# A change to a kernel

A Trainium2 kernel in Tile for eight cores. Each change is traced through the code before it is run; then its result is given, and at the end why.

## The inputs

From the reference program:

~~~python
D_MODEL = 1024
BATCH = 1
SEQ = 512
DEPTH = 1
PLE_DIM = 256
D_MIX = D_MODEL
HEAD_DIM = 64
RMS_EPS = 1e-6
CONV_W = D_MIX // 4
CONV_K = 3
NSA_HEADS = 6
NSA_KV_HEADS = 2
NSA_GROUP = NSA_HEADS // NSA_KV_HEADS
NSA_W = NSA_HEADS * HEAD_DIM
NSA_KV_W = NSA_KV_HEADS * HEAD_DIM
CMP_BLOCK = 32
CMP_STRIDE = 16
SLC_BLOCK = 64
SLC_TOPK = 16
WIN = 512
Q_BLOCK = 128
FORCE_SCORE = 1e4
DIL_PAIRS = ((128, 1), (512, 4), (2048, 16))
DIL_HEADS_PER_PAIR = 2
DIL_HEADS = DIL_HEADS_PER_PAIR * len(DIL_PAIRS)
DIL_W = DIL_HEADS * HEAD_DIM
DIL_BLOCK = 128
IN_SIZES = ((CONV_W,) * 4
            + (NSA_W,) + (NSA_KV_W,) * 6
            + (NSA_HEADS * 3, NSA_W)
            + (DIL_W,) * 4)
D_IN = sum(IN_SIZES)
kernel_name = "hymba_conv_nsa_dilated_hybrid"
_drawn_inputs = setup_float32
def setup_float32(seed: int = 0) -> dict:
    key = jax.random.key(0)
    ks = jax.random.split(key, 13)
    f32 = jnp.float32
    x = jax.random.normal(ks[0], (BATCH, SEQ, D_MODEL), f32)
    p = jax.random.normal(ks[1], (DEPTH, BATCH, SEQ, PLE_DIM), f32)
    norm_mix = 1.0 + 0.05 * jax.random.normal(ks[2], (DEPTH, D_MODEL), f32)
    w_in = jax.random.normal(ks[3], (DEPTH, D_MODEL, D_IN), f32) * D_MODEL ** -0.5
    conv_w = jax.random.normal(ks[4], (DEPTH, CONV_K, CONV_W), f32) * CONV_K ** -0.5
    conv_b = 0.02 * jax.random.normal(ks[5], (DEPTH, CONV_W), f32)
    cmp_pe = 0.5 * jax.random.normal(ks[6], (DEPTH, 2, CMP_BLOCK, HEAD_DIM), f32)
    cmp_w1 = jax.random.normal(ks[7], (DEPTH, 2, CMP_BLOCK * HEAD_DIM, HEAD_DIM), f32) * (CMP_BLOCK * HEAD_DIM) ** -0.5
    cmp_w2 = jax.random.normal(ks[8], (DEPTH, 2, HEAD_DIM, HEAD_DIM), f32) * HEAD_DIM ** -0.5
    w_out = jax.random.normal(ks[9], (DEPTH, D_MIX, D_MODEL), f32) * D_MIX ** -0.5
    w_ple_gate = jax.random.normal(ks[10], (DEPTH, D_MODEL, D_MODEL), f32) * D_MODEL ** -0.5
    w_ple_proj = jax.random.normal(ks[11], (DEPTH, PLE_DIM, D_MODEL), f32) * PLE_DIM ** -0.5
    norm_final = 1.0 + 0.05 * jax.random.normal(ks[12], (D_MODEL,), f32)
    return {"x": x, "p": p, "norm_mix": norm_mix, "w_in": w_in, "conv_w": conv_w,
            "conv_b": conv_b, "cmp_pe": cmp_pe, "cmp_w1": cmp_w1, "cmp_w2": cmp_w2,
            "w_out": w_out, "w_ple_gate": w_ple_gate, "w_ple_proj": w_ple_proj,
            "norm_final": norm_final}
def setup_float32(seed=0):
    import zlib
    import numpy as np
    out = dict(_drawn_inputs(seed))
    spreads = {}
    factors = {'conv_b': 8.0}
    for name, (base, spread) in spreads.items():
        noise = np.random.default_rng([zlib.crc32(name.encode()), seed]).standard_normal(out[name].shape)
        drawn = base * np.exp(spread * noise) if base else spread * noise
        out[name] = __import__('jax').numpy.asarray(drawn.astype(out[name].dtype))
    for name, factor in factors.items():
        out[name] = (out[name] * factor).astype(out[name].dtype)
    return out
def setup_inputs():
    return {k: jnp.asarray(v).astype(jnp.bfloat16) for k, v in setup_float32(0).items()}
~~~

## The kernel

This version passes the check below. Parts that the changes do not touch are left out, as marked.

~~~python
import ml_dtypes
import numpy as np
from concourse import mybir, bass
from concourse.libnrt import ArmIdentity
from concourse.kernels.custom_comms.operand import get_peer_info
BF = mybir.dt.bfloat16
F32 = mybir.dt.float32
I32 = mybir.dt.int32
AF = mybir.ActivationFunctionType
OP = mybir.AluOpType
AX = mybir.AxisListType
ET = mybir.EngineType
NEG = -1.0e30
ENGS = {ET.PE, ET.Activation, ET.DVE, ET.Pool}
EPS = 1e-6
GRP = [list(range(8))]
C_AB, C_AC, C_AH, C_AZ = 0, 256, 512, 768
C_NQ, C_KC, C_VC = 1024, 1408, 1536
C_KV = 1664
C_G, C_NZ = 2176, 2194
C_DQ, C_DK, C_DV, C_DZ = 2578, 2962, 3346, 3730
def input_shard_spec():
    return {"p": (None, None, ("core_a", "core_b", "hbm"), None)}
class Ctx:
    pass
def bc_mid(ap, n):
    return ap.unsqueeze(1).to_broadcast([ap.shape[0], n] + list(ap.shape[1:]))
def bc_last(ap, n):
    return ap.unsqueeze(len(ap.shape)).to_broadcast(list(ap.shape) + [n])
def silu_rows(c, pool, ps, rs, out, rows=slice(0, 128), nm="z"):
    nc = c.nc
    zh = pool.tile([128, 512], F32, name="zh", tag="zh", bufs=2)
    th = pool.tile([128, 512], F32, name="th", tag="th", bufs=2)
    nc.vector.scalar_tensor_tensor(zh[rows], ps, 0.5, rs, op0=OP.mult, op1=OP.mult)
    nc.scalar.activation(th[rows], zh[rows], AF.Tanh)
    if len(out.shape) == 3:
        v = lambda t: t[rows].rearrange("p (s t) -> p s t", s=8)
        nc.vector.scalar_tensor_tensor(out, v(th), 1.0, v(zh), op0=OP.add, op1=OP.mult)
    else:
        nc.vector.scalar_tensor_tensor(out, th[rows], 1.0, zh[rows], op0=OP.add, op1=OP.mult)
def proj_fm(c, psum, w, c0, m):
    nc = c.nc
    ps = psum.tile([128, 512], F32, name="pp", tag="pp", bufs=4)
    for k in range(8):
        nc.tensor.matmul(ps[0:m], lhsT=w[:, k, c0:c0 + m], rhs=c.xgv[:, k, :], start=(k == 0), stop=(k == 7))
    return ps
def warm(c, psum, n, tag="T"):
    if n:
        wu = psum.tile([128, 256], F32, name="wu", tag=tag, bufs=2)
        for i in range(n):
            c.nc.tensor.matmul(wu[:], lhsT=c.ones[:], rhs=c.ones2[:], start=True, stop=True)
def prep(c, psum, pool, krows, w):
    nc = c.nc
    if krows is not None:
        c.ksc = pool.tile([128, 1], F32, name="ksc")
        nc.vector.memset(c.ksc[:], 1.0)
        nc.vector.memset(c.ksc[krows], 0.125)
    gp = psum.tile([128, 16], BF, name="gp", tag="T", bufs=2)
    nc.tensor.transpose(gp[:], c.gr[:], c.ident[0:16, 0:16])
    nc.vector.tensor_copy(c.g16[:], gp[:, 0:8])
    ss = psum.tile([128, 512], F32, name="ss", tag="pp", bufs=4)
    pp = psum.tile([128, 512], F32, name="pp", tag="pp", bufs=4)
    def xg(t0, t1):
        sl = slice(8 * t0, 8 * t1)
        nc.vector.tensor_tensor(c.xg[:, sl].rearrange("p (t k) -> p t k", k=8), c.xT[:, sl].rearrange("p (t k) -> p t k", k=8),
                                bc_mid(c.g16[:], t1 - t0), op=OP.mult)
    def sumsq(t0, t1):
        for k in range(8):
            nc.tensor.matmul(ss[:, t0:t1], lhsT=c.ones[:], rhs=c.sqv[:, k, t0:t1], start=(k == 0), stop=(k == 7))
    def proj(t0, t1):
        for k in range(8):
            nc.tensor.matmul(pp[:, t0:t1], lhsT=w[:, k, :], rhs=c.xgv[:, k, t0:t1], start=(k == 0), stop=(k == 7))
# ... lines 73 to 83 left out
    c.rs = pool.tile([128, 512], F32, name="rs")
    ln = pool.tile([128, 512], F32, name="ln")
    nc.scalar.activation(ln[:], ss[:], AF.Ln, scale=1.0 / 1024.0, bias=c.eps[:])
    nc.scalar.activation(c.rs[:], ln[:], AF.Exp, scale=-0.5)
    nc.scalar.preload_act_table_set("exp_and_others")
    return pp
def prep_pool(c, pool, part=None):
    nc = c.nc
    if part in (None, 0):
        rsb = pool.tile([1, 512], BF, name="rsb")
        nc.gpsimd.tensor_copy(rsb[:], c.rs[0:1])
        c.rsb = rsb
        for n in range(8):
            nc.gpsimd.tensor_scalar(c.gfd[:, n], c.ident[:], c.gf32[:, n:n + 1], None, op0=OP.mult)
        nc.gpsimd.memset(c.F_in[:], 0.0)
    if part in (None, 1):
        nc.gpsimd.tensor_copy(c.xown[:], c.xTv[:, :, 64 * c.S:64 * c.S + 64])
def send(c, i):
    src, dst = ((c.K_out, c.K_in), (c.Z_out, c.Z_in), (c.E_out, c.E_in))[i]
    src = c.xT[:, 0:2048].rearrange("p (s f) -> p s f", s=8) if i == 1 and c.S < 6 else src[:]
    pat = {"rearrange": "R p S f -> S p R f"} if i else {"repeat": "R p f -> S p R f"}
    c.inc = getattr(c, "inc", {})
    c.inc[i] = c.cc.remote_dma_broadcast_einops(dst[:], src, remote_sem=c.cc.sems[i], **pat)
def recv(c, i):
    c.cc.wait_inc(c.cc.sems[i], c.inc[i], acquire=[(c.K_in, c.Z_in, c.E_in)[i][:]])
def rstd_tok(c, psum, pool, perms):
    nc = c.nc
    n = len(perms)
    pt = psum.tile([128, 16], F32, name="rt", tag="O", bufs=2)
    for i, sl in enumerate(perms):
        nc.tensor.matmul(pt[:, i:i + 1], lhsT=c.rsb[0:1, sl], rhs=c.ones[0:1, 0:1], start=True, stop=True)
    rsT = pool.tile([128, n], F32, name="rsT")
    nc.vector.tensor_copy(rsT[:], pt[:, 0:n])
    return rsT
def s2_prefetch(c, part, eng=None):
    dma = (eng or c.nc.sync).dma_start
    wo = c.ins["w_out"][0]
    wg = c.ins["w_ple_gate"][0].rearrange("(k p) n -> p k n", p=128)
    if part == 0:
        dma(out=c.pr[:], in_=c.ins["p"][0, 0])
        dma(out=c.wp[:], in_=c.ins["w_ple_proj"][0].rearrange("(k p) n -> p k n", p=128))
    elif part == 1:
        dma(out=c.wo[:, 6:8, :], in_=wo[0:256, :].rearrange("(j r) n -> r j n", j=2))
        dma(out=c.wo[0:64, 3:5, :], in_=wo[640:768, :].rearrange("(j r) n -> r j n", j=2))
        dma(out=c.wo[64:128, 3:5, :], in_=wo[768:896, :].rearrange("(j r) n -> r j n", j=2))
        dma(out=c.wo[:, 5, :], in_=wo[896:1024, :])
    elif part == 2:
        dma(out=c.wo[:, 0:3, :], in_=wo[256:640, :].rearrange("(j r) n -> r j n", j=3))
        for q in range(3):
            dma(out=c.wg[:, 2 * q:2 * q + 2, :], in_=wg[:, 2 * q:2 * q + 2, :])
    if part == 3:
        dma(out=c.wg[:, 6:8, :], in_=wg[:, 6:8, :])
def s2_pre_a(c, psum):
    nc = c.nc
    ptp = psum.tile([128, 128], BF, name="ptp", tag="O", bufs=2)
    for k in range(2):
        nc.tensor.transpose(ptp[:, 64 * k:64 * k + 64], c.pr[:, 128 * k:128 * k + 128], c.ident[0:64, 0:64])
    nc.scalar.copy(c.pT[:], ptp[:].rearrange("p (k t) -> p k t", k=2))
def s2_pre_b(c, psum):
    nc = c.nc
    ppp = psum.tile([128, 8, 64], F32, name="ppp", tag="pp", bufs=4)
    for n in range(8):
        for k in range(2):
            nc.tensor.matmul(ppp[:, n], lhsT=c.wp[:, k, 128 * n:128 * n + 128], rhs=c.pT[:, k], start=(k == 0), stop=(k == 1))
    return lambda: nc.scalar.activation(c.pph[:], ppp[:], AF.Copy, scale=0.5)
def s2_pre(c, psum):
    s2_pre_a(c, psum)
    s2_pre_b(c, psum)()
def role_A(c, S):
# ... lines 153 to 155 left out
    with tc.sbuf_pool(name="a%d" % S, bufs=1) as pool, tc.psum_pool(name="aps%d" % S, bufs=1) as psum:
        w2 = pool.tile([128, 8, 128], BF, name="wA2")
        w3 = pool.tile([128, 8, 128], BF, name="wA3")
        wv = pool.tile([128, 8, 73], BF, name="wAv")
# ... lines 160 to 173 left out
        with tc.manual_schedule(engines=ENGS):
            send(c, 0)
            cmask = pool.tile([128, 2, 32], BF, name="cmask")
# ... lines 177 to 193 left out
            kq = pool.tile([128, 512], BF, name="kq")
# ... lines 195 to 199 left out
            q01 = pool.tile([128, 512], BF, name="q01")
            nc.vector.tensor_tensor(q01[:], p3[:], rs[:], op=OP.mult)
            V = c.zt[:, 2048:2816].rearrange("p (i e) -> p i e", i=4)
            gt = pool.tile([128, 4, 9], F32, name="gt")
# ... lines 204 to 207 left out
            den = pool.tile([128, 4, 3], F32, name="den")
            def stage_S(i):
                for _ in S_steps(i):
                    pass
            def S_steps(i):
                n = 128 * (i + 1)
                P = {}
                for h in (2, 0, 1):
                    qt, kt = hq[h]
                    tag = "T" if i == 2 and h < 2 else "pp"
                    sp = psum.tile([128, 512], F32, name="S", tag=tag, bufs=2 if tag == "T" else 4)
# ... lines 219 to 221 left out
                    nm = pool.tile([128, 1], F32, name="nm", tag="nm", bufs=6)
# ... lines 223 to 226 left out
                    pr = pool.tile([128, 512], BF, name="pr", tag="pr", bufs=12)
                    nc.scalar.activation(pr[:, 0:n], sp[:, 0:n], AF.Exp, bias=nm[:], accum_out=den[:, i, h:h + 1])
                    P[h] = pr
            def stage_N(i):
                n = 128 * (i + 1)
                sc = pool.tile([128, 3], F32, name="sc", tag="sc", bufs=4)
                nc.vector.reciprocal(sc[:], den[:, i])
                nc.vector.tensor_tensor(sc[:], sc[:], gt[:, i].rearrange("p (h b) -> p h b", b=3)[:, :, 1 + b], op=OP.mult)
                Ps = []
                for h in range(3):
                    ps_ = pool.tile([128, 512], BF, name="ps", tag="ps", bufs=12)
                    nc.vector.tensor_scalar(ps_[:, 0:n], st[i][h][:, 0:n], sc[:, h:h + 1], None, op0=OP.mult)
                    Ps.append(ps_)
                st[i] = Ps
            def stage_T(i):
                n = 128 * (i + 1)
                out = []
                for h in range(3):
                    tp = psum.tile([128, 512], BF, name="T", tag="T" if h < 2 else "pp", bufs=2 if h < 2 else 4)
                    for _ in range((0, 4, 0, 5)[i] if h == 0 else 0):
                        nc.tensor.transpose(tp[:, 0:128], c.ident[:], c.ident[:])
                    for j in range(i + 1):
                        nc.tensor.transpose(tp[:, 128 * j:128 * j + 128], st[i][h][:, 128 * j:128 * j + 128], c.ident[:])
                    pt = pool.tile([128, 512], BF, name="pt", tag="pt", bufs=12)
                    (nc.vector.tensor_copy if h == 0 else nc.scalar.copy)(pt[:, 0:n], tp[:, 0:n])
                    out.append(pt)
                st[i] = out
            def stage_O(i):
                tag = "O" if b == 0 or i in own else "pp"
                o = psum.tile([128, 256], F32, name="O", tag=tag, bufs=2 if tag == "O" else 4)
                st["o%d" % i] = o
                for h in range(3):
                    for j in range(i + 1):
                        nc.tensor.matmul(Odst(o, h), lhsT=V[:, j, Vc(h)], rhs=st[i][h][:, 128 * j:128 * j + 128],
                                         start=(j == 0 and h < 2), stop=(j == i and i not in own), skip_group_check=True)
                if i not in own:
                    O_out(i)
            def Odst(o, h):
                return o[64 * h:64 * h + 64, 0:128] if h < 2 else o[:, 128:256]
            def Vc(h):
                return slice(64, 128) if h < 2 else slice(64, 192) if g == 0 else slice(0, 128)
            def stage_Ocmp(i):
                for h in range(3):
                    nc.tensor.matmul(Odst(st["o%d" % i], h), lhsT=vz[0:96, h, Vc(h)], rhs=st["pcT"][0:96, (i - 2 * b) * 128:(i - 2 * b) * 128 + 128],
                                     start=False, stop=True, skip_group_check=True)
                O_out(i)
            def O_out(i):
                o = st["o%d" % i]
                (nc.scalar.copy if i % 2 == 0 else nc.vector.tensor_copy)(
                    c.E_out[:, 2 * i:2 * i + 2].rearrange("p s (m t) -> p m s t", m=2), o[:].rearrange("p (m s t) -> p m s t", m=2, s=2))
            SC = pool.tile([128, 2, 3, 32], F32, name="SC")
            SCf = SC[:].rearrange("p i h n -> p (i h) n")
            def cmp_S():
                sa = psum.tile([128, 2, 3, 32], F32, name="sa", tag="pp", bufs=4)
                nc.tensor.matmul(sa[:], lhsT=c.ident[:], rhs=cmask[:].unsqueeze(2).to_broadcast([128, 2, 3, 32]), start=True, stop=False, skip_group_check=True)
                for h, (qt, kt) in enumerate(((q01, kc0), (q01, kc1), (kq, kc1))):
                    for ib in range(2):
                        i = 2 * b + ib
                        nc.tensor.matmul(sa[:, ib, h], lhsT=qt[:, 128 * i:128 * i + 128], rhs=kt, start=False,
                                         stop=True, skip_group_check=True)
                saf = sa[:].rearrange("p i h n -> p (i h) n")
                mx = pool.tile([128, 6], F32, name="cmx")
                nc.vector.tensor_reduce(mx[:], saf, axis=AX.X, op=OP.max)
                nc.vector.tensor_tensor(SCf, saf, bc_last(mx[:], 32), op=OP.subtract)
                st["PC"] = PC = pool.tile([128, 6, 32], F32, name="PC")
                nc.scalar.activation(PC[:], SCf, AF.Exp)
            def cmp_N():
                PC = st["PC"]
                dn = pool.tile([128, 6], F32, name="cdn")
                st["PCb"] = PCb = pool.tile([128, 6, 32], BF, name="PCb")
                nc.vector.tensor_reduce(dn[:], PC[:], axis=AX.X, op=OP.add)
                yield
                nc.vector.reciprocal(dn[:], dn[:])
                yield
                nc.vector.tensor_tensor(dn[:].rearrange("p (i h) -> p i h", h=3), dn[:].rearrange("p (i h) -> p i h", h=3),
                                        gt[:, 2 * b:2 * b + 2].rearrange("p i (h b) -> p i h b", b=3)[:, :, :, 0], op=OP.mult)
                yield
                nc.vector.tensor_tensor(PCb[:], PC[:], bc_last(dn[:], 32), op=OP.mult)
                yield
            def cmp_T():
                PCb = st["PCb"]
                tpc = psum.tile([128, 256], BF, name="tpc", tag="pp", bufs=4)
                for _ in range(3):
                    nc.tensor.transpose(tpc[:, 0:128], c.ident[:], c.ident[:])
                for ib in range(2):
                    nc.tensor.transpose(tpc[0:96, 128 * ib:128 * ib + 128], PCb[:, 3 * ib:3 * ib + 3].rearrange("p h n -> p (h n)"), c.ident[:])
                pcT = pool.tile([96, 256], BF, name="pcT")
                nc.scalar.copy(pcT[:], tpc[0:96])
                st["pcT"] = pcT
            def stage_V():
                rsT = rstd_tok(c, psum, pool, [slice(128 * i, 128 * i + 128) for i in range(4)])
                pv = psum.tile([128, 4, 73], F32, name="pv", tag="O", bufs=2)
                for i in range(4):
                    for k in range(8):
                        nc.tensor.matmul(pv[:, i], lhsT=c.xgv[:, k, 128 * i:128 * i + 128], rhs=wv[:, k, :],
                                         start=(k == 0), stop=(k == 7))
                nc.vector.tensor_tensor(gt[:], pv[:, :, 64:73], bc_last(rsT[:], 9), op=OP.mult)
                nc.vector.tensor_tensor(V[:, :, 64:128], pv[:, :, 0:64], bc_last(rsT[:], 64), op=OP.mult)
                nc.scalar.activation(gt[:], gt[:], AF.Tanh, scale=0.5)
            stage_S(3)
            S2 = S_steps(2)
            next(S2)
            stage_V()
            for _ in S2:
                pass
            nc.vector.tensor_scalar(gt[:], gt[:], 0.5, 0.5, op0=OP.mult, op1=OP.add)
            stage_N(3)
            stage_S(1)
# ... lines 335 to 342 left out
            stage_N(0)
            pph_out = s2_pre_b(c, psum)
            cN = cmp_N()
            next(cN)
            stage_T(1)
            pph_out()
            next(cN)
            next(cN)
            next(cN)
            stage_O(3)
            stage_T(0)
            cmp_T()
            stage_O(2)
            stage_O(1)
            stage_O(0)
            stage_Ocmp(own[1])
            stage_Ocmp(own[0])
            warm(c, psum, 2)
def role_C(c, S):
    j = S - 4
    nc, tc, ins = c.nc, c.tc, c.ins
    win = ins["w_in"][0].rearrange("(k p) n -> p k n", p=128)
    def hc(base, p):
        o = base + 64 * (2 * p + j)
        return win[:, :, o:o + 64]
    with tc.sbuf_pool(name="c%d" % S, bufs=1) as pool, tc.psum_pool(name="cps%d" % S, bufs=1) as psum:
        wqk = [pool.tile([128, 8, 128], BF, name="wqk%d" % p) for p in range(3)]
        wv = pool.tile([128, 8, 192], BF, name="wv")
# ... lines 371 to 376 left out
        mB = pool.tile([128, 1152], BF, name="mB")
        m4 = mB[:, 1024:1152]
        mBv = mB[:, 0:1024].rearrange("p (c n) -> p c n", c=4)
        wz = pool.tile([128, 8, 128], BF, name="wz")
# ... lines 381 to 390 left out
        with tc.manual_schedule(engines=ENGS):
# ... lines 392 to 402 left out
            nm = pool.tile([128, 3, 4], F32, name="cnm")
            den = pool.tile([128, 3, 4], F32, name="cden")
            P0 = pool.tile([128, 4, 256], BF, name="P0")
            P12 = pool.tile([128, 2, 4, 128], BF, name="P12")
            def qk_evac(pi, ps):
                q, k = qk[pi]
                nc.vector.tensor_tensor(perm(q[0:64]), nat(ps[0:64]), nat(rs[0:64]), op=OP.mult)
                nc.vector.scalar_tensor_tensor(perm(k[0:64]), nat(ps[64:128]), 0.125, nat(rs[64:128]), op0=OP.mult, op1=OP.mult)
            def S12(pi):
                q, k = qk[pi]
                mm = c.tri[:] if pi == 1 else m4
                sp = psum.tile([128, 4, 128], F32, name="S12", tag="pp", bufs=4)
                for cc in range(4):
                    cs = slice(128 * cc, 128 * cc + 128)
                    nc.tensor.matmul(sp[:, cc], lhsT=q[:, cs], rhs=k[:, cs], start=True, stop=False)
                    nc.tensor.matmul(sp[:, cc], lhsT=c.ident[:], rhs=mm, start=False, stop=True)
                nc.vector.tensor_reduce(nm[:, pi], sp[:], axis=AX.X, op=OP.max, negate=True)
                for cc in range(4):
                    nc.scalar.activation(P12[:, pi - 1, cc], sp[:, cc], AF.Exp, bias=nm[:, pi, cc:cc + 1], accum_out=den[:, pi, cc:cc + 1])
            for ag in range(4):
                src = p0[0:64, 128 * ag:128 * ag + 128].rearrange("p (a c) -> p c a", c=4)
                r_ = rs[0:64, 128 * ag:128 * ag + 128].rearrange("p (a c) -> p c a", c=4)
                nc.vector.tensor_tensor(zq[0:64, :, ag, 32 * ag:32 * ag + 32], src, r_, op=OP.mult)
            nc.vector.scalar_tensor_tensor(k0[0:64], p0[64:128], 0.125, rs[64:128], op0=OP.mult, op1=OP.mult)
            p1 = proj_fm(c, psum, wqk[1], 0, 128)
            qk_evac(1, p1)
            for cc in range(4):
                sp = psum.tile([128, 256], F32, name="S0", tag="pp", bufs=4)
                nc.tensor.matmul(sp[:], lhsT=c.ident[:], rhs=mBv[:, cc], start=True, stop=False)
                nc.tensor.matmul(sp[:, 128:256], lhsT=zq[:, cc, 0], rhs=k0[:, 0:128], start=False, stop=False)
                for ag in range(1, 4):
# ... lines 434 to 436 left out
            S12(1)
            p2 = proj_fm(c, psum, wqk[2], 0, 128)
            qk_evac(2, p2)
            pz = proj_fm(c, psum, wz, 0, 128)
            szA = pool.tile([128, 512], BF, name="szA")
            silu_rows(c, pool, pz[:], rs[:], szA[:])
            S12(2)
            sl = [slice(128 * i, 128 * i + 128) for i in range(4)] + [bass.DynSlice(i, 128, step=4) for i in range(4)]
            M = pool.tile([128, 4], F32, name="cM")
            nc.vector.tensor_tensor(M[:], nm[:, 0], nm[:, 1], op=OP.min)
            nc.vector.tensor_tensor(M[:], M[:], nm[:, 2], op=OP.min)
            e = pool.tile([128, 3, 4], F32, name="ce")
            nc.vector.tensor_tensor(e[:], bc_mid(M[:], 3), nm[:], op=OP.subtract)
            nc.scalar.activation(e[:], e[:], AF.Exp)
            rsT = rstd_tok(c, psum, pool, sl)
            s2_pre_a(c, psum)
            pvb = psum.tile([128, 4, 128], F32, name="pvb", tag="pp", bufs=4)
            for i in range(4):
                for k in range(8):
                    nc.tensor.matmul(pvb[:, i], lhsT=c.xgv[:, k, bass.DynSlice(i, 128, step=4)], rhs=wv[:, k, 64:192], start=(k == 0), stop=(k == 7))
            pva = psum.tile([128, 4, 64], F32, name="pva", tag="pp", bufs=4)
            for i in range(4):
                for k in range(8):
                    nc.tensor.matmul(pva[:, i], lhsT=c.xgv[:, k, 128 * i:128 * i + 128], rhs=wv[:, k, 0:64], start=(k == 0), stop=(k == 7))
            warm(c, psum, 4)
            V12 = pool.tile([128, 4, 128], BF, name="V12")
            nc.vector.tensor_tensor(V12[:], pvb[:], bc_last(rsT[:, 4:8], 128), op=OP.mult)
            nc.vector.tensor_tensor(den[:], den[:], e[:], op=OP.mult)
            tot = pool.tile([128, 4], F32, name="ctot")
            nc.vector.tensor_reduce(tot[:], den[:].rearrange("p a b -> p b a"), axis=AX.X, op=OP.add)
            nc.vector.reciprocal(tot[:], tot[:])
            nc.vector.tensor_tensor(e[:], e[:], bc_mid(tot[:], 3), op=OP.mult)
            Q0 = pool.tile([128, 4, 256], BF, name="Q0")
            Q12 = pool.tile([128, 2, 4, 128], BF, name="Q12")
            for cc in range(4):
                nc.vector.tensor_scalar(Q12[:, 0, cc], P12[:, 0, cc], e[:, 1, cc:cc + 1], None, op0=OP.mult)
                nc.scalar.activation(Q12[:, 1, cc], P12[:, 1, cc], AF.Copy, scale=e[:, 2, cc:cc + 1])
            for cc in range(4):
                nc.vector.tensor_scalar(Q0[:, cc], P0[:, cc], e[:, 0, cc:cc + 1], None, op0=OP.mult)
            PT0 = pool.tile([128, 2, 4, 128], BF, name="PT0")
            PT12 = pool.tile([128, 2, 512], BF, name="PT12")
            def tr12(pi):
                tp = psum.tile([128, 512], BF, name="T", tag="T", bufs=2)
                for cc in range(4):
                    nc.tensor.transpose(tp[:, 128 * cc:128 * cc + 128], Q12[:, pi, cc], c.ident[:])
                (nc.scalar.copy if pi else nc.vector.tensor_copy)(PT12[:, pi], tp[:])
            def tr0(s):
                tp = psum.tile([128, 512], BF, name="T0", tag="pp", bufs=4)
                for cc in range(4):
                    nc.tensor.transpose(tp[:, 128 * cc:128 * cc + 128], Q0[:, cc, 128 * s:128 * s + 128], c.ident[:])
                (nc.vector.tensor_copy if s else nc.scalar.copy)(PT0[:, s], tp[:].rearrange("p (c a) -> p c a", c=4))
            tr12(0)
            tr12(1)
            tr0(1)
            tr0(0)
            V0 = pool.tile([128, 4, 64], BF, name="V0")
            nc.vector.tensor_tensor(V0[:], pva[:], bc_last(rsT[:, 0:4], 64), op=OP.mult)
            R3 = slice(64 * j, 64 * j + 64)
            o01 = psum.tile([128, 512], F32, name="o01", tag="O", bufs=2)
            o2 = psum.tile([128, 512], F32, name="o2", tag="O", bufs=2)
# ... lines 497 to 516 left out
def role_V(c, S):
    nc, tc, ins = c.nc, c.tc, c.ins
    win = ins["w_in"][0].rearrange("(k p) n -> p k n", p=128)
    with tc.sbuf_pool(name="d%d" % S, bufs=1) as pool, tc.psum_pool(name="dps%d" % S, bufs=1) as psum:
        W = {}
        for nm_, eng, base in (("ac", nc.scalar, C_AC), ("ah", nc.scalar, C_AH), ("az", nc.sync, C_AZ), ("ab", nc.sync, C_AB)):
            W[nm_] = pool.tile([128, 8, 256], BF, name="w" + nm_)
            eng.dma_start(out=W[nm_][:], in_=win[:, :, base:base + 256])
        cvr = pool.tile([4, 256], BF, name="cvr")
        nc.sync.dma_start(out=cvr[0:3], in_=ins["conv_w"][0])
        nc.sync.dma_start(out=cvr[3:4], in_=ins["conv_b"][:, :])
        s2_prefetch(c, 0)
        s2_prefetch(c, 1)
        s2_prefetch(c, 2)
        s2_prefetch(c, 3)
        zo = c.Z_out[:].rearrange("p s (m t) -> p s m t", m=4)
        v3 = lambda t: t[:].rearrange("p (s t) -> p s t", s=8)
        with tc.manual_schedule(engines=ENGS):
            send(c, 0)
            us = [pool.tile([128, 514], BF, name="u%d" % j) for j in range(2)]
            for u in us:
                nc.gpsimd.memset(u[:, 0:2], 0.0)
            def mul(ps, nm_):
                t = pool.tile([128, 512], BF, name=nm_, tag=nm_, bufs=2)
                nc.vector.tensor_tensor(t[:], ps[:], c.rs[:], op=OP.mult)
                return t
            pac = prep(c, psum, pool, None, W["ac"][:, :, 0:128])
            rs = c.rs
            ac = mul(pac, "ac")
            cv = pool.tile([128, 2, 4], F32, name="cv")
            cvd = pool.tile([128, 2, 3, 128], BF, name="cvd")
            szs = []
            ys = []
            for j in range(2):
                pah = proj_fm(c, psum, W["ah"], 128 * j, 128)
                if j == 0:
                    for jj in range(2):
                        pcv = psum.tile([128, 4], BF, name="pcv", tag="T", bufs=2)
                        nc.tensor.transpose(pcv[:], cvr[:, 128 * jj:128 * jj + 128], c.ident[0:4, 0:4])
                        nc.vector.tensor_copy(cv[:, jj], pcv[:])
                        for i in range(3):
                            nc.gpsimd.tensor_scalar(cvd[:, jj, i], c.ident[:], cv[:, jj, i:i + 1], None, op0=OP.mult)
                    prep_pool(c, pool)
                    nc.gpsimd.memset(c.E_out[:], 0.0)
                    nc.gpsimd.memset(zo[:, :, 2:4], 0.0)
                    recv(c, 0)
                ah = mul(pah, "ah")
                nc.vector.tensor_tensor(us[j][:, 2:514], ac[:], ah[:], op=OP.mult)
                if j == 0:
                    pac = proj_fm(c, psum, W["ac"], 128, 128)
                    ac = mul(pac, "ac")
            for j in range(2):
                paz = proj_fm(c, psum, W["az"], 128 * j, 128)
                sz = pool.tile([128, 512], F32, name="sz%d" % j)
                silu_rows(c, pool, paz[:], rs[:], sz[:])
                py = psum.tile([128, 512], F32, name="py", tag="O", bufs=2)
                for i in range(3):
                    nc.tensor.matmul(py[:], lhsT=cvd[:, j, i], rhs=us[j][:, i:i + 512], start=(i == 0), stop=(i == 2))
                y = pool.tile([128, 512], BF, name="y%d" % j)
                nc.vector.scalar_tensor_tensor(y[:], py[:], cv[:, j, 3:4], sz[:], op0=OP.add, op1=OP.mult)
                ys.append(y)
            for j in range(2):
                pab = proj_fm(c, psum, W["ab"], 128 * j, 128)
                ab = mul(pab, "ab")
                nc.vector.tensor_tensor(zo[:, :, j], v3(ab), v3(ys[j]), op=OP.mult)
            s2_pre(c, psum)
def role_K(c, S):
    nc, tc, ins = c.nc, c.tc, c.ins
    win = ins["w_in"][0].rearrange("(k p) n -> p k n", p=128)
    with tc.sbuf_pool(name="d%d" % S, bufs=1) as pool, tc.psum_pool(name="dps%d" % S, bufs=1) as psum:
        wk = pool.tile([128, 8, 256], BF, name="wk")
        wz = pool.tile([128, 8, 512], BF, name="wz")
        cw1 = pool.tile([128, 32, 64], BF, name="cw1")
        pen = pool.tile([32, 2, 64], BF, name="pen")
        cw2 = pool.tile([128, 128], BF, name="cw2")
        for g in range(2):
            for v in range(2):
                o, b_ = 128 * g + 64 * v, C_KC + 128 * v + 64 * g
                (nc.sync if g and v else nc.scalar).dma_start(out=wk[:, :, o:o + 64], in_=win[:, :, b_:b_ + 64])
        for kv in range(2):
            nc.sync.dma_start(out=cw1[64 * kv:64 * kv + 64], in_=ins["cmp_w1"][0, kv].rearrange("(l e) o -> e l o", e=64))
# ... lines 598 to 602 left out
        nc.sync.dma_start(out=wz[:, :, 384:512], in_=win[:, :, C_DZ + 256:C_DZ + 384])
        s2_prefetch(c, 0)
        s2_prefetch(c, 1)
        zo = c.Z_out[:].rearrange("p s (m t) -> p s m t", m=4)
        with tc.manual_schedule(engines=ENGS):
            hk = c.zt[0:64, 1024:1088].rearrange("p (g n) -> p g n", g=2)
            hv = c.zt[:, 1088:1152].rearrange("p (g n) -> p g n", g=2)
            KC = pool.tile([128, 16, 2, 34], BF, name="KC")
            for g in range(2):
                if g == 0:
                    p1 = prep(c, psum, pool, None, wk[:, :, 0:128])
                    rs = c.rs
                else:
                    p1 = psum.tile([128, 512], F32, name="pp", tag="pp", bufs=4)
                    for k in range(8):
                        nc.tensor.matmul(p1[:], lhsT=wk[:, k, 128 * g:128 * g + 128], rhs=c.xgv[:, k, :], start=(k == 0), stop=(k == 7))
                    pe = psum.tile([128, 32], BF, name="peT", tag="T", bufs=2)
                    nc.tensor.transpose(pe[:], pen[:].rearrange("l v e -> l (v e)"), c.ident[0:32, 0:32])
                    nc.scalar.copy(KC[:, :, :, 0], bc_last(pe[:, 0:16], 2))
                    nc.scalar.copy(KC[:, :, :, 33], bc_last(pe[:, 16:32], 2))
                nc.vector.tensor_tensor(KC[:, :, g, 1:33], p1[:].rearrange("p (n j) -> p j n", j=16),
                                        rs[:].rearrange("p (n j) -> p j n", j=16), op=OP.mult)
            pcs = []
            for kv in range(2):
                r = slice(64 * kv, 64 * kv + 64)
                pc = psum.tile([128, 2, 64], F32, name="pc%d" % kv, tag="O", bufs=2)
                for l in range(32):
                    if l < 16:
                        nc.tensor.matmul(pc[r, :, 0:32], lhsT=cw1[r, l], rhs=KC[r, l, :, 0:32], start=(l == 0), stop=False, skip_group_check=True)
                    else:
                        nc.tensor.matmul(pc[r, :, 1:33], lhsT=cw1[r, l], rhs=KC[r, l - 16, :, 2:34], start=False, stop=(l == 31), skip_group_check=True)
                pcs.append(pc)
            pz = proj_fm(c, psum, wz, 0, 128)
            zc = pool.tile([128, 2, 31], F32, name="czc")
            tcn = pool.tile([128, 2, 31], F32, name="ctn")
            for kv in range(2):
                r, pc = slice(64 * kv, 64 * kv + 64), pcs[kv]
                nc.vector.tensor_scalar(zc[r], pc[r, :, 1:32], pc[r, 0, 0:1], pc[r, 0, 32:33], op0=OP.add, op1=OP.add)
            nc.scalar.activation(tcn[:], zc[:], AF.Tanh, scale=0.5)
            nc.vector.scalar_tensor_tensor(hk[:, :, 0:31], tcn[0:64], 1.0, zc[0:64], op0=OP.add, op1=OP.mult)
            nc.vector.scalar_tensor_tensor(hv[64:128, :, 0:31], tcn[64:128], 1.0, zc[64:128], op0=OP.add, op1=OP.mult)
            pk = psum.tile([128, 64], F32, name="pk", tag="O", bufs=2)
            nc.tensor.matmul(pk[:], lhsT=cw2[0:64], rhs=hk.rearrange("p g n -> p (g n)"), start=True, stop=True)
            pvc = psum.tile([128, 64], F32, name="pvc", tag="O", bufs=2)
            nc.tensor.matmul(pvc[0:64], lhsT=hv[64:128].rearrange("p g n -> p (g n)"), rhs=cw2[64:128, 0:64], start=True, stop=True)
            nc.vector.tensor_scalar(c.K_out[:, 0:64], pk[:], 0.0625, None, op0=OP.mult)
            nc.scalar.activation(c.K_out[0:64, 64:128], pvc[0:64], AF.Copy, scale=0.5)
            send(c, 0)
            gate = pool.tile([1, 64], BF, name="gate")
            nc.sync.dma_start(out=gate[:], in_=c.K_out[0:1, 0:64])
            s2_prefetch(c, 2)
            s2_prefetch(c, 3)
            prep_pool(c, pool)
            nc.gpsimd.memset(c.E_out[:], 0.0)
            recv(c, 0)
            silu_rows(c, pool, pz[:], rs[:], zo[:, :, 0])
            for m in range(1, 4):
                pz = proj_fm(c, psum, wz, 128 * m, 128)
                silu_rows(c, pool, pz[:], rs[:], zo[:, :, m])
            s2_pre(c, psum)
def s2(c, S):
    nc, tc = c.nc, c.tc
    with tc.psum_pool(name="ps2%d" % S, bufs=1) as ps2, tc.sbuf_pool(name="s2%d" % S, bufs=1) as sp, \
            tc.manual_schedule(engines={ET.PE, ET.Activation, ET.DVE}):
        phs = [ps2.tile([128, 4, 64], F32, name="ph%d" % hf) for hf in range(2)]
        for n in range(8):
            nc.tensor.matmul(phs[n // 4][:, n % 4], lhsT=c.ident[:], rhs=c.xown[:, n], start=(n % 4 == 0), stop=False, skip_group_check=True)
        Zv = c.Z_in[:].rearrange("p r (m t) -> p r m t", m=4)
        pt3 = [ps2.tile([128, 2, 128], F32, name="pt3%d" % i) for i in range(2)]
        def wo_mm(hf, ks, last=False):
            for k, y in ks:
                for n in range(4 * hf, 4 * hf + 4):
                    nc.tensor.matmul(phs[hf][:, n - 4 * hf], lhsT=c.wo[:, k, 128 * n:128 * n + 128], rhs=y, start=False,
                                     stop=(last and k == ks[-1][0]), skip_group_check=True)
        def dummy(n):
            for _ in range(n):
                nc.tensor.matmul(pt3[0][:], lhsT=c.ones[:], rhs=c.ones2[:], start=True, stop=True)
        send(c, 1)
        recv(c, 1)
        send(c, 2)
        recv(c, 2)
        early = [(6, Zv[:, 6, 0]), (7, Zv[:, 6, 1])]
        dummy(4 if S < 6 else 10 if S == 6 else 15)
        wo_mm(0, early)
        wo_mm(1, early)
        dummy(0 if S < 6 else 3)
        Ev = c.E_in[:].rearrange("p r (m t) -> p r m t", m=2)
        t0 = sp.tile([128, 2, 2, 64], BF, name="t0")
        h02 = sp.tile([128, 2, 64], BF, name="h02")
        h15 = sp.tile([128, 2, 64], BF, name="h15")
        nc.vector.tensor_tensor(t0[:], Ev[:, 0:4:2, 0:2], Ev[:, 1:4:2, 0:2], op=OP.add)
        nc.vector.tensor_tensor(h02[:], t0[:, :, 0], Zv[:, 7, 0:3:2], op=OP.mult)
        for i in range(2):
            r = slice(64 * i, 64 * i + 64)
            nc.vector.tensor_tensor(h15[r, 0], t0[r, i, 1], Zv[r, 7, 1], op=OP.mult)
        for i in range(2):
            r = slice(64 * i, 64 * i + 64)
# ... lines 700 to 706 left out
        h2b = sp.tile([128, 8, 64], BF, name="h2b")
        nc.scalar.copy(h2b[:, 0:4], phs[0][:])
        nc.vector.tensor_copy(h2b[:, 4:8], phs[1][:])
        h2p = sp.tile([128, 8, 64], BF, name="h2p")
        nc.vector.tensor_tensor(h2p[:, 0:4], phs[0][:], c.pph[:, 0:4], op=OP.add)
        nc.vector.tensor_tensor(h2p[:, 4:8], phs[1][:], c.pph[:, 4:8], op=OP.add)
        h3 = sp.tile([128, 8, 64], BF, name="h3")
        sq3 = sp.tile([128, 8, 64], BF, name="sq3")
        th = sp.tile([128, 8, 64], BF, name="th2")
        pgs = [ps2.tile([128, 2, 64], F32, name="pg%d" % q, tag="pg%d" % q, bufs=1) for q in range(4)]
# ... lines 717 to 726 left out
        def g1(q):
            s = slice(2 * q, 2 * q + 2)
            nc.vector.tensor_tensor(th[:, s], th[:, s], c.pph[:, s], op=OP.mult)
        def g2(q):
            s = slice(2 * q, 2 * q + 2)
            nc.vector.tensor_tensor(h3[:, s], th[:, s], h2p[:, s], op=OP.add)
            for i in range(2):
                n = 2 * q + i
                hf = n // 4
                nc.tensor.matmul(pt3[n % 4 // 2][64 * hf:64 * hf + 64, n % 2], lhsT=h3[:, n], rhs=c.gfd[:, n], start=True, stop=True)
        ss3 = ps2.tile([128, 1], F32, name="ss3", tag="pg0", bufs=1)
        def ss_mm(ns):
            for n in ns:
                for hf in range(2):
                    nc.tensor.matmul(ss3[64 * hf:64 * hf + 64], lhsT=sq3[:, n], rhs=c.ones[:, 0:1], start=(n == 0), stop=(n == 7))
# ... lines 742 to 753 left out
        r3 = sp.tile([128, 1], F32, name="r3")
# ... lines 755 to 762 left out
def kernel(tc, ins, outs):
# ... lines 764 to 768 left out
    with tc.sbuf_pool(name="common", bufs=1) as pool:
        c.xT = pool.tile([128, 4096], BF, name="xT")
        c.xg = pool.tile([128, 4096], BF, name="xg")
        c.sq = pool.tile([128, 4096], BF, name="sq")
        c.xTv, c.xgv, c.sqv = [t[:].rearrange("p (t k) -> p k t", k=8) for t in (c.xT, c.xg, c.sq)]
        c.gr = pool.tile([16, 128], BF, name="gr")
        c.g16 = pool.tile([128, 8], BF, name="g16")
        c.gf32 = pool.tile([128, 8], F32, name="gf32")
        c.gfd = pool.tile([128, 8, 128], BF, name="gfd")
# ... lines 778 to 783 left out
        c.pr = pool.tile([64, 256], BF, name="pr")
        c.pT = pool.tile([128, 2, 64], BF, name="pT")
        c.pph = pool.tile([128, 8, 64], BF, name="pph")
        c.wo = pool.tile([128, 8, 1024], BF, name="wo")
        c.wg = pool.tile([128, 8, 1024], BF, name="wg")
        c.wp = pool.tile([128, 2, 1024], BF, name="wp")
        c.xown = pool.tile([128, 8, 64], BF, name="xown")
        c.E_out = pool.tile([128, 8, 128], BF, name="E_out")
        c.F_in = pool.tile([128, 2048], F32, name="F_in")
        c.F_out = pool.tile([128, 512], BF, name="F_out")
        c.Z_out = pool.tile([128, 8, 256], BF, name="Z_out")
        c.Z_in = pool.tile([128, 8, 256], BF, name="Z_in")
        c.E_in = pool.tile([128, 8, 128], BF, name="E_in")
        c.K_out = pool.tile([128, 128], BF, name="K_out")
        c.K_in = pool.tile([128, 8, 128], BF, name="K_in")
        c.ident = pool.tile([128, 128], BF, name="ident")
        c.tri = pool.tile([128, 128], BF, name="tri")
        c.ones2 = pool.tile([128, 256], BF, name="ones2")
        c.ones = c.ones2[:, 0:128]
        c.one32 = pool.tile([1, 1], F32, name="one32")
        c.eps = pool.tile([128, 1], F32, name="eps")
# ... lines 805 to 807 left out
        zt = pool.tile([128, 2304], F32, name="zt")
# ... lines 809 to 815 left out
        with tc.psum_pool(name="ps0", bufs=1) as ps0:
            w0 = ps0.tile([128, 256], F32, name="w0")
            for n in range(16):
                nc.tensor.matmul(w0[:], lhsT=c.ones[:], rhs=c.ones2[:], start=True, stop=True)
        with tc.collective(replica_groups=GRP, shared_outs=[c.E_in[:], c.Z_in[:], c.K_in[:]], sems=3) as c.cc:
            for arm in tc.Switch(7 - pid, 8):
                S = c.S = 7 - arm
# ... lines 823 to 831 left out
        F_out, F_in = c.F_out, c.F_in[:].bitcast(BF).rearrange("p (r f) -> p r f", r=8)
        with tc.collective(replica_groups=GRP, shared_outs=[F_in], sems=4) as cc:
            place = {a.logical: a.pa for a in (ArmIdentity(k, n=128) for k in range(128))}
            halves = [slice(0, 64), slice(64, 128)]
            for arm in tc.SwitchCoreId([ET.Pool, ET.SP], n=128):
# ... lines 837 to 843 left out
                else:
                    cc.wait_entry_barrier(synchronizes=[F_in])
                    for gr, ranks in enumerate((range(1, 4), range(4, 8))):
                        rs = slice(ranks[0], ranks[-1] + 1)
                        inc = sum(get_peer_info(pas[q], pas[0]).peer_dma_mask.bit_count() for q in ranks)
                        for h, p in enumerate(halves):
                            cc.wait_inc(cc.sems[2 * gr + h], inc, acquire=[F_in[p, rs]])
                            nc.sync.dma_start(out=ov[h, :, rs], in_=F_in[p, rs])
~~~

## The check

Each version is built for the chip and then run in the instruction-level simulator with its race detector on. The run must end, and the outputs must be finite and agree with the reference within bounds. A version can fail by a data race, a semaphore race, a deadlock, NaN or inf, wrong values, a read of memory that it has not written, or a refusal by the build. The simulator fills memory that was never written with NaN and refuses most reads of bytes that still belong to an earlier tile. Tile gives a tile its slot at its first write; tiles of one tag take their slots in the order in which the code first writes them, while other ready work may be reordered; a deadlock over slots is found when the kernel is built.

## Change 1, to the kernel above

~~~diff
--- before.py
+++ after.py
@@ -95,7 +95,8 @@
         c.rsb = rsb
         for n in range(8):
             nc.gpsimd.tensor_scalar(c.gfd[:, n], c.ident[:], c.gf32[:, n:n + 1], None, op0=OP.mult)
-        nc.gpsimd.memset(c.F_in[:], 0.0)
+        if c.S == 0:
+            nc.gpsimd.memset(c.F_in[:], 0.0)
     if part in (None, 1):
         nc.gpsimd.tensor_copy(c.xown[:], c.xTv[:, :, 64 * c.S:64 * c.S + 64])
 def send(c, i):
@@ -129,9 +130,11 @@
         dma(out=c.wo[:, 5, :], in_=wo[896:1024, :])
     elif part == 2:
         dma(out=c.wo[:, 0:3, :], in_=wo[256:640, :].rearrange("(j r) n -> r j n", j=3))
-        for q in range(3):
+        for q in range(2 if c.S in (4, 5) else 3):
             dma(out=c.wg[:, 2 * q:2 * q + 2, :], in_=wg[:, 2 * q:2 * q + 2, :])
     if part == 3:
+        if c.S in (4, 5):
+            dma(out=c.wg[:, 4:6, :], in_=wg[:, 4:6, :])
         dma(out=c.wg[:, 6:8, :], in_=wg[:, 6:8, :])
 def s2_pre_a(c, psum):
     nc = c.nc
@@ -251,22 +254,20 @@
                     (nc.vector.tensor_copy if h == 0 else nc.scalar.copy)(pt[:, 0:n], tp[:, 0:n])
                     out.append(pt)
                 st[i] = out
-            def stage_O(i):
+            def stage_O(i, heads):
                 tag = "O" if b == 0 or i in own else "pp"
                 o = psum.tile([128, 256], F32, name="O", tag=tag, bufs=2 if tag == "O" else 4)
                 st["o%d" % i] = o
-                for h in range(3):
+                for h in heads:
                     for j in range(i + 1):
                         nc.tensor.matmul(Odst(o, h), lhsT=V[:, j, Vc(h)], rhs=st[i][h][:, 128 * j:128 * j + 128],
-                                         start=(j == 0 and h < 2), stop=(j == i and i not in own), skip_group_check=True)
-                if i not in own:
-                    O_out(i)
+                                         start=(j == 0 and (h < 2) == (heads[0] < 2)), stop=(j == i and i not in own), skip_group_check=True)
             def Odst(o, h):
                 return o[64 * h:64 * h + 64, 0:128] if h < 2 else o[:, 128:256]
             def Vc(h):
                 return slice(64, 128) if h < 2 else slice(64, 192) if g == 0 else slice(0, 128)
-            def stage_Ocmp(i):
-                for h in range(3):
+            def stage_Ocmp(i, heads):
+                for h in heads:
                     nc.tensor.matmul(Odst(st["o%d" % i], h), lhsT=vz[0:96, h, Vc(h)], rhs=st["pcT"][0:96, (i - 2 * b) * 128:(i - 2 * b) * 128 + 128],
                                      start=False, stop=True, skip_group_check=True)
                 O_out(i)
@@ -306,8 +307,6 @@
             def cmp_T():
                 PCb = st["PCb"]
                 tpc = psum.tile([128, 256], BF, name="tpc", tag="pp", bufs=4)
-                for _ in range(3):
-                    nc.tensor.transpose(tpc[:, 0:128], c.ident[:], c.ident[:])
                 for ib in range(2):
                     nc.tensor.transpose(tpc[0:96, 128 * ib:128 * ib + 128], PCb[:, 3 * ib:3 * ib + 3].rearrange("p h n -> p (h n)"), c.ident[:])
                 pcT = pool.tile([96, 256], BF, name="pcT")
@@ -345,18 +344,27 @@
             cN = cmp_N()
             next(cN)
             stage_T(1)
-            pph_out()
             next(cN)
             next(cN)
             next(cN)
-            stage_O(3)
+            P01, P10 = (0, 1, 2), (2, 0, 1)
+            stage_O(3, P10)
+            if 3 not in own:
+                O_out(3)
             stage_T(0)
+            stage_O(2, P10)
             cmp_T()
-            stage_O(2)
-            stage_O(1)
-            stage_O(0)
-            stage_Ocmp(own[1])
-            stage_Ocmp(own[0])
+            if 2 not in own:
+                O_out(2)
+            stage_O(1, P10)
+            if 1 not in own:
+                O_out(1)
+            stage_O(0, P01)
+            if 0 not in own:
+                O_out(0)
+            pph_out()
+            stage_Ocmp(own[1], P10)
+            stage_Ocmp(own[0], P01)
             warm(c, psum, 2)
 def role_C(c, S):
     j = S - 4
@@ -439,7 +447,6 @@
             qk_evac(2, p2)
             pz = proj_fm(c, psum, wz, 0, 128)
             szA = pool.tile([128, 512], BF, name="szA")
-            silu_rows(c, pool, pz[:], rs[:], szA[:])
             S12(2)
             sl = [slice(128 * i, 128 * i + 128) for i in range(4)] + [bass.DynSlice(i, 128, step=4) for i in range(4)]
             M = pool.tile([128, 4], F32, name="cM")
@@ -448,6 +455,10 @@
             e = pool.tile([128, 3, 4], F32, name="ce")
             nc.vector.tensor_tensor(e[:], bc_mid(M[:], 3), nm[:], op=OP.subtract)
             nc.scalar.activation(e[:], e[:], AF.Exp)
+            zh = pool.tile([128, 512], F32, name="zh")
+            nc.vector.scalar_tensor_tensor(zh[:], pz[:], 0.5, rs[:], op0=OP.mult, op1=OP.mult)
+            zth = pool.tile([128, 512], F32, name="zth")
+            nc.scalar.activation(zth[:], zh[:], AF.Tanh)
             rsT = rstd_tok(c, psum, pool, sl)
             s2_pre_a(c, psum)
             pvb = psum.tile([128, 4, 128], F32, name="pvb", tag="pp", bufs=4)
@@ -473,6 +484,7 @@
                 nc.scalar.activation(Q12[:, 1, cc], P12[:, 1, cc], AF.Copy, scale=e[:, 2, cc:cc + 1])
             for cc in range(4):
                 nc.vector.tensor_scalar(Q0[:, cc], P0[:, cc], e[:, 0, cc:cc + 1], None, op0=OP.mult)
+            nc.vector.scalar_tensor_tensor(szA[:], zth[:], 1.0, zh[:], op0=OP.add, op1=OP.mult)
             PT0 = pool.tile([128, 2, 4, 128], BF, name="PT0")
             PT12 = pool.tile([128, 2, 512], BF, name="PT12")
             def tr12(pi):
@@ -534,6 +546,8 @@
         with tc.manual_schedule(engines=ENGS):
             send(c, 0)
             us = [pool.tile([128, 514], BF, name="u%d" % j) for j in range(2)]
+            nc.gpsimd.memset(c.E_out[:], 0.0)
+            nc.gpsimd.memset(zo[:, :, 2:4], 0.0)
             for u in us:
                 nc.gpsimd.memset(u[:, 0:2], 0.0)
             def mul(ps, nm_):
@@ -557,8 +571,6 @@
                         for i in range(3):
                             nc.gpsimd.tensor_scalar(cvd[:, jj, i], c.ident[:], cv[:, jj, i:i + 1], None, op0=OP.mult)
                     prep_pool(c, pool)
-                    nc.gpsimd.memset(c.E_out[:], 0.0)
-                    nc.gpsimd.memset(zo[:, :, 2:4], 0.0)
                     recv(c, 0)
                 ah = mul(pah, "ah")
                 nc.vector.tensor_tensor(us[j][:, 2:514], ac[:], ah[:], op=OP.mult)
@@ -574,11 +586,16 @@
                     nc.tensor.matmul(py[:], lhsT=cvd[:, j, i], rhs=us[j][:, i:i + 512], start=(i == 0), stop=(i == 2))
                 y = pool.tile([128, 512], BF, name="y%d" % j)
                 nc.vector.scalar_tensor_tensor(y[:], py[:], cv[:, j, 3:4], sz[:], op0=OP.add, op1=OP.mult)
-                ys.append(y)
+                yr = pool.tile([128, 512], F32, name="yr%d" % j)
+                nc.vector.tensor_tensor(yr[:], y[:], rs[:], op=OP.mult)
+                ys.append(yr)
             for j in range(2):
-                pab = proj_fm(c, psum, W["ab"], 128 * j, 128)
-                ab = mul(pab, "ab")
-                nc.vector.tensor_tensor(zo[:, :, j], v3(ab), v3(ys[j]), op=OP.mult)
+                for t0, t1 in ((0, 512),) if j == 0 else ((0, 256), (256, 512)):
+                    pab = psum.tile([128, 512], F32, name="pab", tag="pp", bufs=4)
+                    for k in range(8):
+                        nc.tensor.matmul(pab[:, t0:t1], lhsT=W["ab"][:, k, 128 * j:128 * j + 128], rhs=c.xgv[:, k, t0:t1],
+                                         start=(k == 0), stop=(k == 7))
+                    nc.vector.tensor_tensor(zo[:, t0 // 64:t1 // 64, j], v3(pab)[:, t0 // 64:t1 // 64], v3(ys[j])[:, t0 // 64:t1 // 64], op=OP.mult)
             s2_pre(c, psum)
 def role_K(c, S):
     nc, tc, ins = c.nc, c.tc, c.ins
@@ -605,6 +622,7 @@
         s2_prefetch(c, 1)
         zo = c.Z_out[:].rearrange("p s (m t) -> p s m t", m=4)
         with tc.manual_schedule(engines=ENGS):
+            nc.gpsimd.memset(c.E_out[:], 0.0)
             hk = c.zt[0:64, 1024:1088].rearrange("p (g n) -> p g n", g=2)
             hv = c.zt[:, 1088:1152].rearrange("p (g n) -> p g n", g=2)
             KC = pool.tile([128, 16, 2, 34], BF, name="KC")
@@ -651,15 +669,14 @@
             gate = pool.tile([1, 64], BF, name="gate")
             nc.sync.dma_start(out=gate[:], in_=c.K_out[0:1, 0:64])
             s2_prefetch(c, 2)
-            s2_prefetch(c, 3)
             prep_pool(c, pool)
-            nc.gpsimd.memset(c.E_out[:], 0.0)
             recv(c, 0)
             silu_rows(c, pool, pz[:], rs[:], zo[:, :, 0])
             for m in range(1, 4):
                 pz = proj_fm(c, psum, wz, 128 * m, 128)
                 silu_rows(c, pool, pz[:], rs[:], zo[:, :, m])
             s2_pre(c, psum)
+            s2_prefetch(c, 3, nc.scalar)
 def s2(c, S):
     nc, tc = c.nc, c.tc
     with tc.psum_pool(name="ps2%d" % S, bufs=1) as ps2, tc.sbuf_pool(name="s2%d" % S, bufs=1) as sp, \
@@ -677,9 +694,9 @@
         def dummy(n):
             for _ in range(n):
                 nc.tensor.matmul(pt3[0][:], lhsT=c.ones[:], rhs=c.ones2[:], start=True, stop=True)
-        send(c, 1)
+        for i in (1, 2) if S < 6 else (2, 1):
+            send(c, i)
         recv(c, 1)
-        send(c, 2)
         recv(c, 2)
         early = [(6, Zv[:, 6, 0]), (7, Zv[:, 6, 1])]
         dummy(4 if S < 6 else 10 if S == 6 else 15)
~~~

### Trace

1. The hunks, in order.
 - `prep_pool`: the `F_in` memset (GpSimd) runs only for `c.S == 0`.
 - `s2_prefetch`: for S 4 and 5, `wg[:, 4:6]` moves from part 2 to part 3.
 - `stage_O`/`stage_Ocmp`: a head order, a new `start` expression, and `O_out` moved to the caller; tags "O" and "pp".
 - `cmp_T`: three dummy transposes into `tpc` go.
 - `role_A` tail: new order, with `pph_out()` later.
 - `role_C`: `silu_rows` is split into `zh`, `zth` and a late `szA`.
 - `role_V`: the memsets of `E_out` and `zo[:, :, 2:4]` go earlier; `ys` become F32 `yr`; `pab` is split in two for j = 1.
 - `role_K`: `E_out` memset earlier; prefetch part 3 goes last, on the ACT queue.
 - `s2`: both sends come before both receives, in order (2, 1) for S >= 6; semaphores `sems[1]` and `sems[2]`.

2. `F_in`. Does any other core read it? The printed reader is `nc.sync.dma_start(out=ov[h, :, rs], in_=F_in[p, rs])`, with ranks 1..3 and 4..7. Its increment uses `get_peer_info(pas[q], pas[0])`, so the receiver is rank 0. `for arm in tc.Switch(7 - pid, 8)` with `S = 7 - arm` gives S = pid, so the core that still clears the tile is the receiver. `acquire=[F_in[p, rs]]` precedes each read, and row 0 is not read through `rs`. Lines 837 to 843 are left out; the printed part needs no memset elsewhere. The tile's first write is now in the last arm, S = 0, still before the second collective. This closes on the printed lines.

3. `s2_prefetch`. With S = 4, part 2 gives q = 0, 1 (wg 0:2, 2:4) and part 3 gives 4:6 and 6:8. The other roles give q = 0, 1, 2 and then 6:8. All eight k blocks are written provided part 3 is called. The before version already needed part 3 for 6:8, and role_C's calls lie in left-out lines. In `role_K`, part 3 goes to `nc.scalar`, a plain DMA into SBUF, which ACT may issue; the reader of `c.wg` is a later matmul that Tile orders after the DMA.

4. `start` flags, order P10 = (2, 0, 1). At h = 2, j = 0: `(h < 2) == (heads[0] < 2)` is False == False, so start is set. The output is `o[:, 128:256]` on 128 partitions, so the has_written bits of the whole bank in four quadrants are cleared, then set for columns 128:256. At h = 0, j = 0: True == False, no start. Columns 0:128 on partitions 0-63 have clear bits, so the matmul overwrites; j = 1 adds. h = 1 does the same on partitions 64-127. The Trainium skill's PSUM page states both rules: `first_mm` clears the 2 KiB bank over the written quadrants, and a matmul without it overwrites where the bit is clear.

5. Order P01 = (0, 1, 2), used for i = 0. h = 0 starts on quadrants 0-1 and h = 1 on quadrants 2-3. h = 2 has True/False unequal, so no start; its columns 128:256 are clear in all four quadrants and are overwritten. `stage_Ocmp` has `start=False` throughout and writes the same columns after `stage_O` of that tile set every bit, so it adds. No second start lands in a bank already holding a partial sum: h = 1 clears quadrants that h = 0 did not write. Sums are right.

6. Is each output copied once? `stage_O` drops `O_out`; the callers have `if 3 not in own`, `2`, `1`, `0`, and `stage_Ocmp` copies the own pair. All four `i` reach `E_out` for either b.

7. Slots of tag "O", bufs 2. For b = 0 all of o3, o2, o1, o0 use it. o3 is emptied by `O_out(3)` (DVE) before o1's first write. o2 is emptied by `O_out(2)` (ACT) after `cmp_T` and before `stage_O(1)`. `cmp_T` waits on `PCb`, whose writer is the last `next(cN)`, ahead of everything. No cycle. For b = 1, o3 and o2 hold both slots to the end, and o1 and o0 take "pp".

8. Slots of tag "pp", bufs 4, for b = 1: `ppp`, T of stage 1 (h = 2), T of stage 0 (h = 2), `tpc`, o1, o0. Does o1 wait for `ppp`, whose only reader `pph_out()` now comes on ACT after `O_out(0)`? If o1 had to take exactly `ppp`'s slot, PE would wait for ACT's `pph_out`, while ACT's `O_out(0)` would wait for PE. Slots come from a free pool, however: when o1 is first written, stage 1's T was read by `nc.scalar.copy` emitted much earlier, so a slot other than `ppp`'s is free. The same holds for o0, with stage 0's T copied before `cmp_T`. At most `ppp`, `tpc`, o1 and o0 are live, which is four. It closes under free-pool allocation; lines 335 to 342 are left out and could only hold tiles from before `ppp`.

9. `cmp_T`. The removed transposes wrote `tpc[:, 0:128]`; the copy reads `tpc[0:96]`, all 256 columns, which the two remaining transposes write (96 partitions, 128 columns each). No unwritten read.

10. `role_C`. `pz` now stays live across `S12(2)`. The next pp tiles are `S12`, then `pvb` and `pva`; the `zh` operation that reads `pz` is emitted before `pvb` is written. The live count is at most two around there, so no slot cycle. `zh` = 0.5·pz·rs, `zth` = tanh, and `szA` = (zth + 1)·zh, the formula of `silu_rows`; one PSUM input per DVE instruction. `szA`'s readers in lines 497 to 516 come later. The two F32 tiles replace four rotating ones, so space falls.

11. `role_V`. Before: zo = (pab·rs)·y. Now: `yr` = y·rs, zo = pab·yr; equal up to rounding, with fewer bf16 roundings. For j = 1 the pieces (0, 256) and (256, 512) write `zo` s 0:4 and 4:8, each [128, 4, 64], from the matching half of its own `pab`. Each half starts its own bank group. The unread halves stay unwritten harmlessly. SBUF grows by about 2 KiB after the `ab` tiles go.

12. Early memsets. `E_out` and zo m = 2:4 in `role_V` are cleared on Pool; the zo conv writes cover m = 0, 1, so they are disjoint. In `role_K`, all m = 0..3 are written by `silu_rows`, and `E_out` has no other writer there. The sends in `s2` read both after these writers.

13. Sends. `send(c, 1)` and `send(c, 2)` use different destinations and `sems[1]`, `sems[2]`; each wait has its own `c.inc[i]`, set by its send before `recv`. Can a core starve? No send now waits for a peer's Z or E: S = 6 sends E (zeros) then Z, S = 0 sends Z then E, and then both wait. Sending E before receiving Z overwrites nothing, since `E_in` and `Z_in` are separate and used once. For S < 6 the Z source is `xT`, whose writers are long done. An increment for one index cannot meet the other's wait.

14. Weighing. No fault followed from the traced lines. The riskiest new access is o1's first write in "pp" for b = 1 while `ppp` is unread; the earlier `nc.scalar.copy` of the stage T tile, which frees another slot, closes it. Second is `F_in` left unwritten on cores 1 to 7, closed by rank 0 being its only printed reader. The forecast is a pass, with the remaining risk in a slot deadlock.

Verdict before the run: it passes the check (chance of passing: 77 in 100).

### Result

The version passed the check.

## Why change 1 passed

A near version read memory that it had not written, or went out of bounds:

~~~text
concourse.bass_interp.WorkerFailure: Worker process crashed during simulation: 5 (exit code 1), 6 (exit code 1)
Worker 5 raised RuntimeError: Attempt to read data for sbuf tensor wg_122 (id: 17) accessed memory that's uninitialized
(The other workers' errors are in this exception's `raised`, and on stderr.)
~~~

From that version to this one:

~~~diff
--- before.py
+++ after.py
@@ -134,4 +134,6 @@
             dma(out=c.wg[:, 2 * q:2 * q + 2, :], in_=wg[:, 2 * q:2 * q + 2, :])
     if part == 3:
+        if c.S in (4, 5):
+            dma(out=c.wg[:, 4:6, :], in_=wg[:, 4:6, :])
         dma(out=c.wg[:, 6:8, :], in_=wg[:, 6:8, :])
 def s2_pre_a(c, psum):
~~~

The place where this change could most easily break is the split of the `w_ple_gate` load. For S 4 and 5, part 2 now runs `for q in range(2 if c.S in (4, 5) else 3)`, so it writes only `c.wg[:, 0:4, :]`. The third pair of blocks, `c.wg[:, 4:6, :]`, must then come from part 3, and the added `if c.S in (4, 5): dma(out=c.wg[:, 4:6, :], in_=wg[:, 4:6, :])` supplies it. Together with `wg[:, 6:8, :]` all eight blocks are written. The other roles still load q = 0, 1, 2 in part 2.

The near version lacks exactly those two lines. Its run stopped with worker 5 reading uninitialized memory in `wg_122`; worker 6's error is not shown. Blocks 4 and 5 are the ones that its S = 4 and 5 arms leave unwritten. Two workers crashed, as many as there are such arms; how the worker numbers map to S is not shown.

The rule comes from the check: a version fails by a read of memory that it has not written. Tile's ordering does not supply a missing writer. The role_C calls to `s2_prefetch` and the `c.wg` matmuls are in left-out lines; the pass shows that both parts are called there.

On a chip. No chip run of this version is shown, and a pass in the simulator leaves that open.

The trace in hindsight. The forecast was right. Step 3 decided it: it counted q = 0, 1, then 4:6 and 6:8, and found all eight blocks written. The closing step nevertheless ranked o1's "pp" slot and `F_in` as the riskiest accesses, not `wg`.

Step 10's "The two F32 tiles replace four rotating ones, so space falls" holds for slots: the one `silu_rows` call removed there used tags "zh" and "th" with `bufs=2`, four slots of 2 KiB, and two tiles of 2 KiB take their place, if no left-out line of role_C uses those tags.

Step 5 is too wide in "No second start lands in a bank already holding a partial sum": in order P01 the start of h = 1 lands in the bank that holds h = 0's sum, and it is harmless only because it clears other quadrants, as the step goes on to say.

Step 13 is wrong in "and then both wait", and its "No send now waits for a peer" suggests that a send waited before. By default `cc.wait_inc` only declares the expected count and holds no engine; the core's later accesses to the buffers in `acquire=` wait. In the old order too, `recv(c, 1)` did not hold back `send(c, 2)`.

Steps 2, 3, 8 and 10 leaned on left-out lines: 837 to 843, role_C's calls, 335 to 342, and 497 to 516. The pass settles the slot-deadlock doubt for the build and the calls of part 3.

To carry over. When a load is split between prefetch parts by core, list for each core which blocks every part writes and check that their union covers the whole tile before its first read.
